# A change to a kernel

A Trainium2 kernel in raw Bass. Each change is traced through the code before it is run; then its result is given, and at the end why.

## The inputs

From the reference program:

~~~python
D_MODEL = 1024
BATCH = 1
SEQ = 512
DEPTH = 1
MIX_WIDTH = D_MODEL
GMLP_WIDTH = MIX_WIDTH // 2
RWKV_WIDTH = MIX_WIDTH - GMLP_WIDTH
HEAD_DIM = 64
GMLP_HEADS = GMLP_WIDTH // HEAD_DIM
RWKV_HEADS = RWKV_WIDTH // HEAD_DIM
CHUNK = 128
DECAY_LORA = 32
ICLR_LORA = 32
GATE_LORA = 96
RWKV_PROJ = 3 * RWKV_WIDTH + DECAY_LORA + ICLR_LORA + GATE_LORA
IN_WIDTH = 2 * GMLP_WIDTH + RWKV_PROJ
N_GROUPS = 4
EXPERTS_PER_GROUP = 8
N_EXPERTS = N_GROUPS * EXPERTS_PER_GROUP
TOP_K = 2
EXPERT_HIDDEN = 512
MOE_BLOCK = 128
RMS_EPS = 1e-6
LN_EPS = 1e-5
GN_EPS = 64e-5
DEPTH_2 = 2
PLE_DIM = 256
N_EVEN = (DEPTH_2 + 1) // 2
N_ODD = DEPTH_2 // 2
SSD_HEADS = 16
SSD_HEAD_DIM = 64
SSD_INNER = SSD_HEADS * SSD_HEAD_DIM
SSD_GROUPS = 2
SSD_HPG = SSD_HEADS // SSD_GROUPS
SSD_STATE = 128
SSD_CONV = 4
SSD_CHUNK = 128
SSD_XBC = SSD_INNER + 2 * SSD_GROUPS * SSD_STATE
SC_DIM = 1024
SC_CONV = 3
MIX_IN = SSD_INNER + SSD_XBC + SSD_HEADS + 3 * SC_DIM
MIX_OUT = SSD_INNER + SC_DIM
def setup_inputs(seed=0):
    out = dict(first_inputs(seed))
    for name, value in second_inputs(seed + 1).items():
        if name != "x":
            out[name + "_2"] = value
    return out
def setup_inputs(seed=0):
    import zlib
    import numpy as np
    out = dict(_drawn_inputs(seed))
    spreads = {}
    factors = {'ada_b': 4.974,
     'norm1_g': 3.462,
     'gmlp_ln_w': 7.621,
     'gmlp_ln_b': 29.05,
     'gmlp_bs': 3.46,
     'rwkv_w2': 6.962,
     'rwkv_a0': 2.727,
     'rwkv_k_k': 26.138,
     'rwkv_k_a': 5.449,
     'rwkv_gn_w': 27.071,
     'rwkv_gn_b': 46.335,
     'norm2_g': 3.524,
     'router_group_b': 8.0,
     'router_expert_b': 22.628,
     'ssd_conv_b_2': 8.0,
     'ssd_d_2': 4.399,
     'ssd_norm_w_2': 29.595,
     'b_qkv_2': 8.0,
     'attn_sinks_2': 8.0,
     'b_o_2': 5.052,
     'b_ple_gate_2': 8.0}
    for name, (base, spread) in spreads.items():
        noise = np.random.default_rng([zlib.crc32(name.encode()), seed]).standard_normal(out[name].shape)
        drawn = base * np.exp(spread * noise) if base else spread * noise
        out[name] = jnp.asarray(drawn.astype(out[name].dtype))
    for name, factor in factors.items():
        out[name] = (out[name] * factor).astype(out[name].dtype)
    return out
~~~

## The kernel

This version passes the check below. Parts that the changes do not touch are left out, as marked.

~~~python
from contextlib import ExitStack
import numpy as np
import concourse.bass as bass
from concourse import mybir
ALU = mybir.AluOpType
ACT = mybir.ActivationFunctionType
AX = mybir.AxisListType
F32 = mybir.dt.float32
I32 = mybir.dt.int32
F32R = mybir.dt.float32r
P = 128
SEQ = 512
# ... lines 13 to 15 left out
HD = 64
LEVELS = 7
RAW = 4
RING = 8
UNIT = 2048
# ... lines 21 to 44 left out
FAST_AT = 3 * UNIT
# ... lines 46 to 49 left out
Q_CHANNELS = np.array([h * HD + d for h in Q_HEADS for d in range(HD)])
# ... lines 51 to 59 left out
def rows(w, k0, nk, cols):
    w = np.asarray(w)[k0 * P:(k0 + nk) * P][:, cols]
# ... lines 62 to 67 stand in the diff
    ("c", 8, lambda a: chan(a["c"])), ("ada_b", 48, lambda a: chan(a["ada_b"][0])),
    ("norm1_g", 8, lambda a: chan(a["norm1_g"][0])), ("norm2_g", 8, lambda a: chan(a["norm2_g"][0])),
    ("final_g", 8, lambda a: chan(a["final_norm_g"])),
] + [(n, -(-(hi - lo) // P), lambda a, lo=lo, hi=hi: chan(a["rwkv_mu"][0][lo:hi])) for n, lo, hi in MU] + [
# ... lines 72 to 74 left out
] + [
    ("conv_w", 48, lambda a: np.concatenate([chan(a["ssd_conv_w_2"][0][t]) for t in range(4)], 1)),
    ("conv_b", 12, lambda a: chan(a["ssd_conv_b_2"][0])),
    ("sc_w", 24, lambda a: np.concatenate([chan(a["sc_conv_w_2"][0][t]) for t in range(3)], 1)),
    ("d_skip", 8, lambda a: chan(np.repeat(np.asarray(a["ssd_d_2"][0]), HD))),
# ... lines 80 to 119 left out
def dense_plan():
# ... lines 121 to 145 left out
        mat(("sc_ch", j), "w_in_mix_2", 0,
            np.r_[3600 + P * j:3728 + P * j, 4624 + P * j:4752 + P * j])
# ... lines 148 to 154 stand in the diff
    for j, h in ((0, 1), (1, 1), (0, 0), (1, 0), (2, 1), (2, 0), (3, 1), (3, 0)):
        mat(("mix_out", j), "w_out_mix_2", 0, cols(256 * j, 256 * j + 256), 8 * h)
# ... lines 157 to 182 left out
PLAN, N_FIRST = dense_plan()
SPLIT_UNITS = [i for i, p in enumerate(PLAN) if p[0][0] not in ("ada",)]
SPLIT_NO = {i: n for n, i in enumerate(SPLIT_UNITS)}
# ... lines 186 to 188 left out
FAST = [i for i, p in enumerate(PLAN) if p[0][0] == "gu" and p[0][2] >= PLAIN_GU]
FAST_NO = {u: i for i, u in enumerate(FAST)}
N_FAST = len(FAST) // 2
# ... lines 192 to 194 left out
def raw_plan():
    slot, use, before = ([None] * len(PLAN) for _ in range(3))
    last, uses = [None] * RAW, [0] * RAW
# ... lines 198 to 209 left out
RAW_SLOT, RAW_USE, RAW_BEFORE = raw_plan()
# ... lines 211 to 225 left out
LAST = PAIRS - 1
# ... lines 227 to 234 left out
GROUPS = [q for g in dict.fromkeys(p[0] for p in PLAN)
          if g[0] != "ada" and not (g[0] == "gu" and g[2] >= PLAIN_GU)
          for q in ([(*g, h) for h in range({"zv": 2, "ple_w": 4}[g[0]])] if g[0] in ("zv", "ple_w") else [g])]
GROUP_NO = {g: i for i, g in enumerate(GROUPS)}
LAST_GROUP = ("ple_g", 1, 3)
MIX_ORDER = (0, 3, 1, 2)
def aux_plan():
# ... lines 242 to 257 left out
        a += two("xt", d, 6) + [("gns", d - 1), ("gg", d - 1), ("mo", d, 1)]
    a += [("gnm", 3), ("gnv", 3), ("gg", 3), ("gns", 3)]
# ... lines 260 to 269 stand in the diff
            a += [("lnm", which, layer), ("lnv", which, layer), ("lnb", which, layer)]
    return a
AUX = aux_plan()
AUX_NO = {name: i for i, name in enumerate(AUX)}
assert len(AUX_NO) == len(AUX)
# ... lines 275 to 295 left out
        self.eng, self.sem, self.n = eng, sem, 0
# ... lines 297 to 302 left out
def build(nc, x_t, params, w_dense, p_t, w_moe, out_t, stop=None):
    ctx = ExitStack()
    with ctx:
# ... lines 306 to 310 left out
        sem = Named(nc, ctx)
# ... lines 312 to 317 left out
        reset = sb("reset", SEQ)
# ... lines 319 to 323 left out
        psD = ctx.enter_context(nc.psum_tensor("psD", [P, 2, 2, 512], F32))
        psA = ctx.enter_context(nc.psum_tensor("psA", [P, 4, 512], F32))
        ident, ones, blk = (masks[:, P * i:P * i + P] for i in range(3))
        strict_u = masks[:, 3 * P:4 * P]
        pair = masks[:, 3 * P:5 * P].rearrange("p (a t) -> p a t", a=2)
        level = [masks[:, (5 + i) * P:(6 + i) * P] for i in range(LEVELS)]
        FOUR = gain[:, 28:29]
        def pc(name, j=None, n=1):
            lo, w = PCOL[name]
            return par[:, lo:lo + w] if j is None else par[:, lo + j:lo + j + n]
        def flat(lo, n):
            return arena[:, lo:lo + n]
# ... lines 336 to 358 left out
        def ring_of(u, nk, nco):
            lo = RAW_SLOT[u] * UNIT
            return ring[:, lo:lo + nk * nco].rearrange("p (k n) -> p k n", k=nk)
        def bank(name):
            return psA[:, AUX_NO[name] % 4, :]
# ... lines 364 to 367 left out
        def ready(eng, name):
            eng.wait_ge(sem("aux_ready"), AUX_NO[name] + 1)
        def freed(name):
            return sem(f"aux_free{AUX_NO[name] % 4}")
        def group_ready(eng, group):
            eng.wait_ge(sem("units_done"), last_unit(("zv",) if group[0] == "zv" else group) + 1)
        def group_freed(group):
            return sem(f"pair_free{GROUP_NO[group] % 2}")
        def loaded(eng, u):
            eng.wait_ge(sem(f"ring_full{RAW_SLOT[u]}"), 16 * RAW_USE[u])
        def fast_parts(at, n):
            lo = at - FAST_AT
            return [fast_r[:, lo + i * n:lo + i * n + n] for i in range(2)]
        def parts_of(u, nk, nco):
# ... lines 382 to 386 left out
            lo = 2 * (SPLIT_NO[u] % 2) * UNIT
            return [ring_r[:, lo + UNIT * i:lo + UNIT * i + nk * nco].rearrange("p (k n) -> p k n", k=nk)
                    for i in range(2)]
        def area_r(lo, tiles):
            if (lo, tiles) not in rounded:
                rounded[lo, tiles] = nc.alloc_sbuf_tensor_at(f"rounded{lo}_{tiles}", [P, tiles * SEQ], F32R,
                                                             offset=arena_at + 4 * lo)
            return rounded[lo, tiles][:, :].rearrange("p (k t) -> p k t", k=tiles)
        def parts(hi, lo, tiles):
            return area_r(hi, tiles), area_r(lo, tiles)
# ... lines 397 to 444 left out
        def two_banks(name):
            at = AUX_NO[name] % 4
# ... lines 447 to 451 left out
            return INV_T[32 * b:32 * b + 32].rearrange("p (o c j i) -> p o c j i", o=2, c=NCH, j=4)[:, :, c]
        FILLED_XI = [(32, 64, 0, 32), (96, P, 64, 96)]
# ... lines 454 to 460 stand in the diff
        idx = ints[:, 0:BLOCKS]
        over_i = ints[:, 36:37 + MAX_OVER]
# ... lines 463 to 470 left out
        def take_small(n, *shape):
            lo = at[0]
            at[0] += n
            v = msmall[:, lo:lo + n]
# ... lines 475 to 514 left out
        YS = [flat(12800, 1024), flat(13824, 512)]
# ... lines 516 to 575 left out
        def token_rows_on_chip(eng):
            for n in range(4):
                eng.wait_ge(sem(f"aux_free{n}"), (AUX_NO[("ht", 3, 1)] - n) // 4 + 1)
        def moe_sync(sp_, load_dense):
# ... lines 580 to 601 left out
            with sp_.If(n_over > 0):
                sp_.wait_ge(sem("m_used"), len(BLOCK_ORDER))
                for b in range(MAX_OVER):
                    ex = sp_.value_load(over_i[0:1, b:b + 1], min_val=0, max_val=N_EXP - 1)
                    for j in range(6):
                        if j == 4:
                            sp_.wait_ge(sem("o_pe"), b * 4 + 2)
                        dst, src = expert_unit(bass.ds(ex, 1), j, over_tile(j))
                        sp_.dma_start(dst, src).then_inc(sem("o_weights"), 16)
# ... lines 611 to 713 left out
        def moe_act(act, step, root, ahead, x_hi):
# ... lines 715 to 723 left out
            act.activation(GE, GD, ACT.Exp).then_inc(sem("logit_exp"), 1)
            for m in range(4):
                if m == 2:
                    act.wait_ge(sem("logit_diff"), 2)
                    act.activation(E2, E2, ACT.Exp).then_inc(sem("logit_exp"), 1)
                for h in range(2):
                    n_ = ("ht", m, h)
                    ready(act, n_)
                    act.activation(HT[:, m, 512 * h:512 * h + 512], bank(n_), ACT.Copy).then_inc(freed(n_), 1)
                    act.wait_ge(freed(n_), AUX_NO[n_] // 4 + 1)
                act.dma_start(token_rows[P * m:P * m + P, :], HT[:, m, :]).then_inc(sem("rows_out"), 16)
            def take_rows(name):
                filled_in(act, name)
                act.activation(fill_target(name), fill_source(name), ACT.Copy).then_inc(taken(name), 1)
# ... lines 738 to 743 left out
            def y_copy(p):
# ... lines 745 to 749 left out
                dst = YL if p == LAST else YS[0]
                act.activation(dst.rearrange("p (h n) -> p h n", h=2), y_banks, ACT.Copy).then_inc(sem("y_copied"), 1)
# ... lines 752 to 799 left out
        def moe_vector(dve, step, take, inv_sqrt, ahead, x_lo, by_token):
# ... lines 801 to 867 left out
            def one_hots(table, lo, n, rows_):
                step(dve.tensor_tensor(table, bc(IOTA[:, lo:lo + n], [P, 8, n], 1), bc(BLK, [P, 8, n], 2), ALU.is_equal))
                step(dve.tensor_tensor(table, table, bc(PAIR, [P, 8, n], 2), ALU.mult))
                for h in range(2):
                    hs_ = slice(4 * h, 4 * h + 4)
# ... lines 873 to 1030 left out
            for k in range(4):
                dve.nop().then_inc(freed(("comb", k)), 1)
# ... lines 1033 to 1042 left out
        def moe_tensor(pe, aux, filled, dense, colsum, product, keep_clock, spread):
# ... lines 1044 to 1101 left out
            for n in range(2):
                pe.wait_ge(sem(f"pair_free{n}"), sum(1 for g in GROUPS[:GROUP_NO[("w_out", 3)] + 1]
# ... lines 1104 to 1132 left out
            def gate_up_block(j, p):
# ... lines 1134 to 1137 left out
                first, last = j == 0, j == 3
# ... lines 1139 to 1201 left out
            for n in range(4):
                pe.wait_ge(sem(f"aux_free{n}"), (AUX_NO[("idx",)] - n) // 4 + 1)
# ... lines 1204 to 1286 left out
            for k in range(4):
                filled(pe.nop())
# ... lines 1289 to 1305 stand in the diff
        Z_P = parts(18432, 27648, 8)
        YS_HI = [area_r(lo, n)[:, k, :] for lo, n in ((18432, 8), (22528, 6), (31744, 2)) for k in range(n)]
        YS_LO = area_r(4096, 16)
        X_P = parts(4096, 8192, 8)
        SUM_P = [v.rearrange("p a t -> p (a t)") for v in parts(12288, 16384, 8)]
        HID_P = parts(20480, 26624, HS)
# ... lines 1312 to 1314 left out
        CB = [area(lo, 4)[:, :, 256:512] for lo in (4096, 8192)]
# ... lines 1316 to 1318 left out
        SIG, PT_P = area(12288, 8), parts(13312, 14336, 2)
# ... lines 1320 to 1371 left out
        def raw_quarters(s, i, n=1):
            lo = RAW_SLOT[FAST[s]] * UNIT
# ... lines 1374 to 1388 left out
        def second_pool(pool, step):
            def mean_part(n):
                partial_sum(pool, step, [X[:, k, :] for k in range(6)], ln_part(n), "x_res", KT * n)
            def weight_sums(s):
# ... lines 1393 to 1397 left out
                pool.tensor_tensor(block_pair(S13), block_pair(raw_quarters(s, 1, 2)),
                                   raw_quarters(s, 0).unsqueeze(1).to_broadcast([P, 2, QUARTER]), ALU.add)\
                    .then_inc(sem("w_sums"), 1)
                if s % N_FAST > 0:
                    pool.wait_ge(sem("pair_lo"), 2 * s)
                pool.wait_ge(sem("w_sums"), 2 * s + 1)
# ... lines 1404 to 1409 stand in the diff
            mean_part(1)
            part_ready(pool, "q", KT - 1)
# ... lines 1412 to 1421 left out
        def second_act(act, step, root, ahead, x_hi):
            for j in range(8):
# ... lines 1424 to 1428 left out
                act.activation(GB[j % 2], dbank(g)[:, 0, :], ACT.Copy).then_inc(sem("sc_c"), 1)
# ... lines 1430 to 1434 left out
            act.activation(DT[2][0:16], DT[1][0:16], ACT.Exp, scale=-1.0).then_inc(sem("dt_exp"), 1)
            act.activation(gain[0:16, 56:57], pc("a_log")[0:16], ACT.Exp).then_inc(sem("dt_exp"), 1)
            for j in range(4):
                ahead.enter(("sc_b", j))
                group_ready(act, ("sc_b", j))
                ahead.leave(("sc_b", j))
# ... lines 1441 to 1447 stand in the diff
                    group_ready(act, g)
# ... lines 1449 to 1468 stand in the diff
                if h >= 4:
                    act.wait_ge(sem("yd"), h // 2 - 1)
                act.activation(CE[h % 4], bank(n_), ACT.Exp)
                for c in range(4):
                    cs = slice(P * c, P * c + P)
                    ins = act.activation(GB[h % 4][:, cs], bank(n_)[:, cs], ACT.Relu, bias=acst[:, c, h:h + 1],
                                         scale=-1.0)
                ins.then_inc(freed(n_), 1)
                act.wait_ge(freed(n_), AUX_NO[n_] // 4 + 1)
                act.activation(GB[h % 4], GB[h % 4], ACT.Exp, scale=-1.0).then_inc(sem("seg_exp"), 1)
            def even_head(h):
                n_ = ("acs", h)
                act.wait_ge(sem("seg"), h // 2 + 1)
                act.activation(CE[h % 4], bank(n_), ACT.Exp).then_inc(freed(n_), 1)
                act.activation(GB[h % 4], GB[h % 4], ACT.Exp).then_inc(sem("seg_exp"), 1)
# ... lines 1484 to 1489 stand in the diff
            for k in range(KT):
                x_hi(Z_P[0][:, k, :], X[:, k, :])
            for j in range(8):
# ... lines 1493 to 1501 left out
                if j == 5:
                    for k in range(8, 16):
                        x_hi(YS_HI[k], YS2[:, k, :])
            for j in range(8):
                act.wait_ge(sem("z_mul"), j + 1)
                act.activation(SQK[:, j, :], YS2[:, j, :], ACT.Square).then_inc(sem("y_sq"), 1)
# ... lines 1508 to 1533 left out
            for layer in range(2):
                if layer == 1:
                    act.wait_ge(sem("att_consts"), 1)
                    act.activation(CONST_R[:, 0:2 * P], BAND, ACT.Copy).then_inc(sem("att_consts"), 1)
                    act.activation(CONST_R[:, 2 * P:3 * P], ident, ACT.Copy).then_inc(sem("att_consts"), 1)
                    ahead.leave(("vv",))
                    for i in range(N_ATT + 4):
# ... lines 1541 to 1555 left out
                        if i < N_ATT:
# ... lines 1557 to 1565 left out
                            act.activation(sink_term, sink_term, ACT.Exp).then_inc(sem("att_moved"), 1)
# ... lines 1567 to 1583 left out
                def pair_hi(s, which):
# ... lines 1585 to 1591 left out
                    act.activation((G13, G24)[which][layer][0], (S13, S24)[which], ACT.Copy).then_inc(sem("pair_hi"), 1)
                def silu(s):
                    act.wait_ge(sem("fast_moved"), 4 * s + 4)
                    cb = CB[s % 2]
                    act.activation(cb[:, 2, :], fast_banks(s)[0][:, 0, 0:256], ACT.Silu)
                    act.activation(cb[:, 3, :], cb[:, 3, :], ACT.Silu).then_inc(sem("fast_silu"), 1)
# ... lines 1598 to 1651 left out
                def ple_copy(h):
# ... lines 1653 to 1656 left out
                    ins.then_inc(group_freed(g), 1)
# ... lines 1658 to 1667 left out
                for j in range(4):
# ... lines 1669 to 1674 left out
                    for b in range(2):
                        if g == LAST_GROUP and b == 1:
                            ins.then_inc(group_freed(g), 1)
# ... lines 1678 to 1680 left out
                    ins.then_inc(group_freed(g), 1)
# ... lines 1682 to 1686 left out
        def second_vector(dve, step, take, inv_sqrt, ahead, x_lo, by_token):
            def done_with(g):
                dve.nop().then_inc(group_freed(g), 1)
            for j in range(8):
# ... lines 1691 to 1695 left out
                dve.tensor_tensor(pr, GB[j % 2], dbank(g)[:, 1, :], ALU.mult).then_inc(sem("sc_prod"), 1)
# ... lines 1697 to 1720 left out
            def softplus_end(x, s_, s2, q_):
# ... lines 1722 to 1725 left out
                step(dve.scalar_tensor_tensor(q_, q_, 2.0, x, ALU.mult, ALU.add))
                dve.wait_ge(sem("dt_exp"), 2)
# ... lines 1728 to 1734 stand in the diff
                                       last.unsqueeze(1).to_broadcast([16, 16, 4]), ALU.mult))
                dve.nop().then_inc(sem("acs_ready"), 1)
            def decays():
# ... lines 1738 to 1740 left out
                take(n_, dve.tensor_copy(DTT, bank(n_)[:, 64:128]))
                n_ = ("last",)
                ready(dve, n_)
                step(dve.tensor_copy(DEC, bank(n_)[:, 0:64]))
                take(n_, dve.tensor_tensor(dee, bank(n_)[:, 0:64].rearrange("p (h c) -> p c h", h=16), acst, ALU.subtract))
                dve.nop().then_inc(sem("last_in"), 1)
            for j in range(8):
# ... lines 1748 to 1751 left out
                step(dve.tensor_tensor(YS2[:, 8 + j, :], YS2[:, 8 + j, :], dbank(g)[:, j % 2, :], ALU.mult))
# ... lines 1753 to 1755 left out
                if j == 1:
                    middle = softplus_start()
# ... lines 1758 to 1769 stand in the diff
                dve.nop().then_inc(sem("conv_b"), 1)
# ... lines 1771 to 1813 stand in the diff
                                         ALU.mult, ALU.add).then_inc(sem("yd_taken"), 1)
            def head_start(h):
                n_ = ("acs", h)
# ... lines 1817 to 1819 left out
                for c in range(4):
                    cs, at_s = slice(P * c, P * c + P), acst[:, c, h:h + 1]
                    ins = dve.tensor_scalar(GB[h % 4][:, cs], bank(n_)[:, cs], at_s, at_s, ALU.min, ALU.subtract)
# ... lines 1823 to 1836 stand in the diff
            ahead.leave(("z", 0))
            def ys_lo(j):
                part_hi_ready(dve, "ys", j)
                dve.tensor_tensor(YS_LO[:, j, :], YS2[:, j, :], YS_HI[j], ALU.subtract)\
                   .then_inc(sem("x_lo"), 1)
            for j in range(8):
# ... lines 1843 to 1848 left out
                dve.tensor_tensor(YS2[:, j, :], YS2[:, j, :], ZT[j % 4], ALU.mult).then_inc(sem("z_mul"), 1)
# ... lines 1850 to 1865 left out
            def layer_norm(n):
# ... lines 1867 to 1873 left out
                dve.nop().then_inc(freed(m_), 1)
# ... lines 1875 to 1881 left out
                for k in range(KT + 1):
# ... lines 1883 to 1885 left out
                    if k >= 1:
                        part_hi_ready(dve, (("gu", "ple")[n % 2], layer), k - 1)
                        dve.scalar_tensor_tensor(X_P[1][:, k - 1, :], X[:, k - 1, :],
                                                 pc(f"ln_{which}_b", 8 * layer + k - 1), X_P[0][:, k - 1, :],
                                                 ALU.add, ALU.subtract).then_inc(sem("x_lo"), 1)
                dve.wait_ge(sem("ln_s"), KT * (n + 1))
                dve.nop().then_inc(freed(b_), 1)
# ... lines 1893 to 1912 left out
            for layer in range(2):
# ... lines 1914 to 1921 left out
                def input_sums():
# ... lines 1923 to 1925 left out
                    dve.tensor_tensor(t1, xq[0][0], xq[0][1], ALU.subtract).then_inc(sem("x_sums"), 1)
                    dve.wait_ge(sem("x_sums"), 4 * layer + 1)
                    dve.scalar_tensor_tensor(t2, t1, -1.0, xq[1][1], ALU.mult, ALU.subtract).then_inc(sem("x_sums"), 1)
                    dve.tensor_tensor(t3, xq[1][1], xq[0][1], ALU.subtract).then_inc(sem("x_sums"), 1)
                    dve.wait_ge(sem("x_sums"), 4 * layer + 2)
                    dve.scalar_tensor_tensor(t4, t2, -1.0, xq[1][0], ALU.mult, ALU.subtract).then_inc(sem("x_sums"), 1)
                    for i in range(4):
# ... lines 1933 to 1936 left out
                        cs = slice(1024 * i, 1024 * i + 1024)
                        dve.tensor_tensor(SUM_P[1][:, cs], SUMS[i], SUM_P[0][:, cs], ALU.subtract)\
                           .then_inc(sem("x_lo"), 1)
                def pair_lo(s, which):
                    dve.wait_ge(sem("pair_hi"), 2 * s + which + 1)
                    hi, lo_ = (G13, G24)[which][layer]
                    dve.tensor_tensor(lo_, (S13, S24)[which], hi, ALU.subtract).then_inc(sem("pair_lo"), 1)
                def early_sums(s):
# ... lines 1945 to 1947 left out
                    dve.tensor_tensor(cb[:, 1, :], dc[:, 1, 0:256], cb[:, 2, :], ALU.add).then_inc(sem("fast_moved"), 1)
                    fast_done(dve, s, 3)
                    dve.wait_ge(sem("fast_moved"), 4 * s + 1)
                    dve.tensor_tensor(cb[:, 1, :], dc[:, 0, 0:256], cb[:, 1, :], ALU.add).then_inc(sem("fast_moved"), 1)
# ... lines 1952 to 1963 left out
                def hidden(s):
                    cb = CB[s % 2]
# ... lines 1966 to 1968 left out
                def hidden_lo(s):
# ... lines 1970 to 1972 left out
                    dve.tensor_tensor(lo_, CB[s % 2][:, 0:2, :], hi, ALU.subtract).then_inc(sem("x_lo"), 1)
# ... lines 1974 to 2025 left out
                for j in range(4):
                    g = ("ple_g", layer, j)
                    ahead.enter(g)
                    dve.wait_ge(group_freed(g), GROUP_NO[g] // 2 + 1)
                    if j == 0:
                        dve.wait_ge(sem("ln_x"), KT * (2 * layer + 2))
                    for k in (2 * j, 2 * j + 1):
                        if g == LAST_GROUP and k % 2 == 1:
                            dve.nop().then_inc(sem("result"), 1)
                            dve.wait_ge(group_freed(g), GROUP_NO[g] // 2 + 2)
# ... lines 2036 to 2096 left out
        def second_tensor(pe, aux, filled, dense, colsum, weights, product, tile_of, spread_stat, keep_clock):
            xr = tile_of(X0_P)
            for j in range(8):
                dense(("sc_ch", j), xr, at="x0" if j == 0 else None)
            dense(("dt",), xr, (16,))
            for j in range(4):
                dense(("sc_b", j), xr)
            pe.wait_ge(sem("acs_ready"), 1)
            out = aux(("da_t",))
            for c in range(4):
                cs = slice(P * c, P * c + P)
                pe.transpose(out[:, 16 * c:16 * c + 16], DT[7][0:16, cs], ident[0:16, 0:16])
# ... lines 2109 to 2171 stand in the diff
                dense(("z", j), tile_of(Z_P), at="z" if j == 1 else None)
            def mix_out(j, part, at=None):
                dense(("mix_out", j), lambda k: (YS_HI[k], YS_LO[:, k, :]), at=at, order=lambda k: (k + 8) % 16,
# ... lines 2175 to 2184 left out
            xr = tile_of(X_P)
# ... lines 2186 to 2221 left out
            def seven_products(s, run):
# ... lines 2223 to 2239 left out
                before = [("gu", layer, j) for j in range(2)] if run[0] % N_FAST == 0 else [("down", layer, 0, j) for j in (2, 3)]
                if s % N_FAST == 0:
                    n_ = ("lnb", "mix", layer)
                    pe.wait_ge(freed(n_), AUX_NO[n_] // 4 + 1)
                elif at_ == 0:
                    g = ("down", layer, 0, 0)
                    pe.wait_ge(group_freed(g), GROUP_NO[g] // 2 + 1)
# ... lines 2247 to 2249 left out
                else:
                    pe.wait_ge(group_freed(before[0]), GROUP_NO[before[0]] // 2 + 1)
                pe.wait_ge(sem("w_lo"), SPLIT_NO[FAST[s]] + 1)
                counted(fast(ab[:, 0, :], own, A11, tokens(0, 0), True))
                if at_ == 1:
                    pe.wait_ge(group_freed(before[1]), GROUP_NO[before[1]] // 2 + 1)
# ... lines 2256 to 2366 left out
        def _(sp_):
            sp_.dma_start(XF, x_t).then_inc(sem("x_in"), 16)
            sp_.dma_start(par[:, :], params).then_inc(sem("par_in"), 16)
            def load(i):
                _, nk, nco, _ = PLAN[i]
                slot, before = RAW_SLOT[i], RAW_BEFORE[i]
                if before is not None:
                    if before in SPLIT_NO:
                        sp_.wait_ge(sem("w_lo"), SPLIT_NO[before] + 1)
                    else:
                        sp_.wait_ge(sem("units_done"), before + 1)
                    if before in FAST_NO:
                        sp_.wait_ge(sem("w_sums"), 2 * FAST_NO[before] + 2)
# ... lines 2380 to 2384 left out
                lo = slot * UNIT
# ... lines 2386 to 2409 left out
        def _(pool):
# ... lines 2411 to 2457 left out
            for d in range(1, NCH):
# ... lines 2459 to 2466 left out
                if d == 1:
                    pool.wait_ge(sem("gm2_in"), 16)
                    pool.wait_ge(freed(("mo", 0, 0)), AUX_NO[("mo", 0, 0)] // 4 + 1)
# ... lines 2470 to 2655 left out
        def _(dve):
# ... lines 2657 to 2670 left out
            def take(name, ins):
                ins.then_inc(freed(name), 1)
                dve.wait_ge(freed(name), AUX_NO[name] // 4 + 1)
# ... lines 2674 to 2696 left out
            lo = PCOL["mu_r"][0]
# ... lines 2698 to 2703 left out
            def normed(tiles):
                for k in tiles:
                    ins = dve.tensor_tensor(H[:, k, :], X[:, k, :], small[:, :], ALU.mult)
# ... lines 2707 to 2873 left out
            def columns(c, i):
                n_ = ("mo", c, i)
                ready(dve, n_)
                lo = 16 + 8 * c + 4 * i
# ... lines 2878 to 3018 left out
        def _(pe):
            done_aux = [0]
            def aux(name):
                n = done_aux[0]
                assert AUX[n] == name, (AUX[n], name)
                done_aux[0] += 1
                if n >= 4:
                    pe.wait_ge(sem(f"aux_free{n % 4}"), n // 4)
                return psA[:, n % 4, :]
            def filled(mm):
                mm.then_inc(sem("aux_ready"), 1)
# ... lines 3030 to 3037 left out
            def keep_clock(bank_, n):
                for _ in range(n):
                    pe.matmul(bank_, ones, masks[:, 0:SEQ], start=True, stop=True)
            def dense(group, rhs, widths=(P, P), at=None, order=lambda k: k, part=None, half_done=None):
                n = GROUP_NO[group]
                if n >= 2 and part != 1:
                    pe.wait_ge(sem(f"pair_free{n % 2}"), n // 2)
                if part != 1:
                    keep_clock(dbank(group)[:, 0, :], WARM.get(at, 0))
                units = UNITS_OF[group]
                k0, total = 0, sum(nk for _, nk, _ in units)
                for i, (u, nk, nco) in enumerate(units):
                    if part is not None and i != part:
                        k0 += nk
                        continue
                    w = weights(u, nk, nco)
                    offs = [sum(widths[:b]) for b in range(len(widths))]
                    def column(b, k):
                        off, width = offs[b], widths[b]
                        return product(dbank(group)[0:width, b, :], [v[:, k, off:off + width] for v in w],
                                       rhs(order(k0 + k)), k0 + k == 0, k0 + k == total - 1)
                    if at is not None:
                        for k in range(nk):
                            part_ready(pe, at, order(k0 + k))
                            for b in range(len(widths)):
                                mm = column(b, k)
                    else:
                        for b in range(len(widths)):
                            for k in range(nk):
                                mm = column(b, k)
                            if b == 0 and half_done is not None:
                                mm.then_inc(sem(half_done), 1)
                    mm.then_inc(sem("units_done"), 1)
                    k0 += nk
# ... lines 3072 to 3260 left out
            def y(c):
# ... lines 3262 to 3265 left out
                for h in range(8):
                    j, hp = h // 2, slice(HD * (h % 2), HD * (h % 2) + HD)
                    o_ = out[hp, P * j:P * j + P]
# ... lines 3269 to 3420 left out
def kernel(**inputs):
# ... lines 3422 to 3424 left out
    dense = np.zeros((len(PLAN) + 2, P, UNIT), np.float32)
# ... lines 3426 to 3443 left out
~~~

## The check

Each version is built for the chip and then run in the instruction-level simulator with its race detector on. The run must end, and the outputs must be finite and agree with the reference within bounds. A version can fail by a data race, a semaphore race, a deadlock, NaN or inf, wrong values, a read of memory that it has not written, or a refusal by the build. The simulator fills memory that was never written with NaN and refuses most reads of bytes that still belong to an earlier tile.

## Change 1, to the kernel above

~~~diff
--- before.py
+++ after.py
@@ -62,6 +62,8 @@
     return w.reshape(nk, P, -1).transpose(1, 0, 2)
 def quarters(first, second, columns):
     return np.stack([rows(w, k0, 4, columns) for w, k0 in ((second, 0), (second, 4), (first, 0), (first, 4))], 1)
+XBC_ORDER = (4, 5, 0, 1, 2, 3)
+XBC_TILES = [2 * j + b for j in XBC_ORDER for b in range(2)]
 MU = [("mu_r", 0, 512), ("mu_k", 512, 1024), ("mu_v", 1024, 1536), ("mu_xwa", 1536, 1600),
       ("mu_xg", 1600, 1696)]
 PARAMS = [
@@ -148,7 +150,7 @@
     mat(("dt",), "w_in_mix_2", 0, cols(2560, 2576))
     for j in range(4):
         mat(("sc_b", j), "w_in_mix_2", 0, cols(2576 + 256 * j, 2832 + 256 * j))
-    for j in range(6):
+    for j in XBC_ORDER:
         mat(("xbc", j), "w_in_mix_2", 0, cols(1024 + 256 * j, 1280 + 256 * j))
     for j in range(4):
         mat(("z", j), "w_in_mix_2", 0, cols(256 * j, 256 * j + 256))
@@ -260,10 +262,9 @@
     a += [("ss", 2), ("sb", 2), ("lg",), ("lt",)] + [("ht", m, h) for m in range(4) for h in range(2)] + [("rank",), ("idx",)]
     a += [("comb", k) for k in range(4)]
     a += [("da_t",), ("last",)]
-    a += [("bct", c) for c in range(4)] + [("xst", c, h) for c in range(4) for h in range(2)]
-    a += [("cb", g) for g in range(2)]
-    a += [("stt", c, g) for c in range(3) for g in range(2)]
-    a += [("acs", h) for h in range(16)]
+    a += [("bct", c) for c in range(4)] + [("cb", g) for g in range(2)] + [("acs", h) for h in range(4)]
+    a += [("xst", c, 0) for c in range(4)] + [("stt", c, 0) for c in range(3)] + [("xst", c, 1) for c in range(4)]
+    a += [("acs", h) for h in range(4, 10)] + [("stt", c, 1) for c in range(3)] + [("acs", h) for h in range(10, 16)]
     a += [("gss", g) for g in range(2)]
     for layer in range(2):
         for which in ("mix", "ffn"):
@@ -454,7 +455,7 @@
         FILLED_XT = [(0, 32, 32, 64), (64, 96, 96, P), (0, 64, 64, P)]
         SIDE, OVER = PAIRS, PAIRS + SIDE_SLOTS
         BLOCKS = OVER + MAX_OVER
-        X0_P = parts(14336, 27648, 8)
+        X0_P = parts(14336, 18432, 8)
         token_rows = nc.dram_tensor("token_rows", (SEQ, D), F32, kind="Internal").ap()
         pair_rows = nc.dram_tensor("pair_rows", (2 * SEQ, D), F32, kind="Internal").ap()
         ints = nc.alloc_sbuf_tensor_at("ints", [P, 112], I32, offset=at_byte[0])
@@ -1289,17 +1290,20 @@
         YS2, BC = area(4096, 16), area(12288, 4)
         XDT = flat(14336, 4096).rearrange("p (c n) -> p c n", c=4)
         HIN = [flat(18432 + 1024 * c, 1024) for c in range(3)]
-        DT = [flat(21504 + 512 * i, 512) for i in range(8)]
-        SELH = flat(21504, 2048).rearrange("p (h t) -> p h t", h=16)
+        DT = [flat(27648 + 512 * i, 512) for i in range(8)]
+        SELH = area_r(22528, 4).rearrange("p k t -> p (k t)").rearrange("p (h t) -> p h t", h=16)
+        ACS_P, ACS_ROWS = area_r(24576, 1)[:, 0, :], flat(24576, 512)
         GB = [flat(25600 + 512 * i, 512) for i in range(4)]
         CE = [flat(27648 + 512 * i, 512) for i in range(4)]
         CBM = [flat(29696 + 512 * g, 512) for g in range(2)]
         BTOK = flat(30720, 1024).rearrange("p (c g n) -> p c g n", c=4, g=2)
-        XDE = [flat(lo, 1024) for lo in (31744, 23552)]
+        XDE_TILE = [flat(lo, 512) for lo in (21504, 22016, 31744, 32256)]
+        def xde(c, g):
+            return XDE_TILE[c if g == 0 else (3, 0, 1)[c]]
         ACST, DTT, DEC, DEE = (flat(32768 + 64 * i, 64) for i in range(4))
         acst, dtt, dee = (t.rearrange("p (c h) -> p c h", c=4) for t in (ACST, DTT, DEE))
         dec = DEC.rearrange("p (h c) -> p h c", h=16)
-        YD = [psD[:, GROUP_NO[("xbc", 5)] % 2, b, :] for b in range(2)]
+        YD = [psD[:, GROUP_NO[("xbc", XBC_ORDER[-1])] % 2, b, :] for b in range(2)]
         ZT = [GB[0], GB[1], GB[2], GB[3]]
         SQ = flat(14336, 4096)
         SQK = area(14336, 8)
@@ -1404,6 +1408,20 @@
                 step(pool.tensor_tensor(S24[:, 0:QUARTER], S13[:, 0:QUARTER], raw_quarters(s, 2), ALU.add))
                 pool.tensor_tensor(S24[:, QUARTER:2 * QUARTER], S24[:, 0:QUARTER], raw_quarters(s, 3), ALU.add)\
                     .then_inc(sem("w_sums"), 1)
+            def odd_head(h):
+                pool.wait_ge(sem("seg_exp"), h)
+                pool.tensor_tensor(CE[h % 4], CE[h % 4], BC[:, 2 + h // 8, :], ALU.mult).then_inc(sem("head_ce"), 1)
+            odd_head(1)
+            odd_head(3)
+            last = ("xst", 3, 1)
+            pool.wait_ge(freed(last), AUX_NO[last] // 4 + 1)
+            ready(pool, ("stt", 2, 0))
+            for c in range(3):
+                pool.tensor_tensor(xde(c, 1).rearrange("p (h v) -> p h v", h=8),
+                                   XDT[:, c, 512:1024].rearrange("p (h v) -> p h v", h=8),
+                                   dee[:, c, 8:16].unsqueeze(2).to_broadcast([P, 8, HD]), ALU.mult).then_inc(sem("xde"), 1)
+            for h in range(5, 16, 2):
+                odd_head(h)
             mean_part(0)
             for s in range(N_FAST):
                 weight_sums(s)
@@ -1441,7 +1459,7 @@
             act.wait_ge(sem("last_in"), 1)
             act.activation(DEE, DEE, ACT.Exp).then_inc(sem("last_exp"), 1)
             act.activation(DEC, DEC, ACT.Exp).then_inc(sem("last_exp"), 1)
-            for q in range(12):
+            for i, q in enumerate(XBC_TILES):
                 g, b = ("xbc", q // 2), q % 2
                 if b == 0:
                     ahead.enter(g)
@@ -1449,20 +1467,20 @@
                 dst = YS2[:, q, :] if q < 8 else BC[:, q - 8, :]
                 act.activation(dst, dbank(g)[:, b, :], ACT.Identity, scale=pc("conv_w", 36 + q),
                                bias=pc("conv_b", q)).then_inc(sem("conv_a"), 1)
-                act.wait_ge(sem("conv_b"), q + 1)
+                act.wait_ge(sem("conv_b"), i + 1)
                 act.activation(dst, dst, ACT.Silu).then_inc(sem("xbc_done"), 1)
                 if b == 1:
                     ahead.leave(g)
-            for c in range(4):
-                n_ = ("bct", c)
-                ready(act, n_)
-                act.activation(BTOK[:, c].rearrange("p g n -> p (g n)"), bank(n_)[:, 0:256], ACT.Copy)\
-                   .then_inc(freed(n_), 1)
-            for g in range(2):
+                if q == 1:
+                    for c in range(4):
+                        n_ = ("bct", c)
+                        ready(act, n_)
+                        act.activation(BTOK[:, c].rearrange("p g n -> p (g n)"), bank(n_)[:, 0:256], ACT.Copy)\
+                           .then_inc(freed(n_), 1)
+            def first_state(g):
                 n_ = ("stt", 0, g)
                 ready(act, n_)
                 act.activation(HIN[0][:, 512 * g:512 * g + 512], bank(n_), ACT.Copy).then_inc(freed(n_), 1)
-            step(act.activation(CE[3][:, 0:1], DTT[:, 0:1], ACT.Exp))
             def odd_head(h):
                 n_ = ("acs", h)
                 ready(act, n_)
@@ -1484,6 +1502,10 @@
             for h in range(0, 16, 2):
                 odd_head(h + 1)
                 even_head(h)
+                if h == 2:
+                    first_state(0)
+                if h == 8:
+                    first_state(1)
                 if h == 12:
                     ahead.leave(("z", 0))
             act.wait_ge(sem("yd"), 8)
@@ -1728,7 +1750,11 @@
                 da, acs = DT[6][0:16], DT[7][0:16]
                 step(dve.tensor_scalar(da, q_, gain[0:16, 56:57], -1.0, ALU.mult, ALU.mult))
                 step(dve.tensor_tensor_scan(acs, reset[0:16, :], da, 0.0, ALU.mult, ALU.add))
-                step(dve.tensor_copy(SELH[0:16], ident[0:16, 0:16].unsqueeze(2).to_broadcast([16, 16, P])))
+                step(dve.tensor_copy(SELH[0:32], ident[0:32, 0:16].unsqueeze(2).to_broadcast([32, 16, P])))
+                step(dve.tensor_copy(SELH[32:48], ident[32:48, 32:48].unsqueeze(2).to_broadcast([16, 16, P])))
+                step(dve.memset(ACS_ROWS[0:32], 0.0))
+                step(dve.tensor_copy(ACS_P[0:16], acs))
+                step(dve.tensor_tensor(ACS_P[32:48], acs, ACS_P[0:16], ALU.subtract))
                 last = acs.rearrange("h (c t) -> h c t", c=4)[:, :, P - 1]
                 dl = DT[6][0:16, 0:64].rearrange("p (h c) -> p h c", h=16)
                 step(dve.tensor_tensor(dl, ident[0:16, 0:16].unsqueeze(2).to_broadcast([16, 16, 4]),
@@ -1758,12 +1784,12 @@
                 elif j == 3:
                     softplus_end(*middle)
             decays()
-            for q in range(12):
+            for i, q in enumerate(XBC_TILES):
                 g, b = ("xbc", q // 2), q % 2
                 dst = YS2[:, q, :] if q < 8 else BC[:, q - 8, :]
                 if b == 0:
                     ahead.enter(g)
-                dve.wait_ge(sem("conv_a"), q + 1)
+                dve.wait_ge(sem("conv_a"), i + 1)
                 for t in (1, 2, 3):
                     step(dve.scalar_tensor_tensor(dst[:, t:SEQ], dbank(g)[:, b, 0:SEQ - t],
                                                   pc("conv_w", 12 * (3 - t) + q), dst[:, t:SEQ], ALU.mult, ALU.add))
@@ -1771,43 +1797,34 @@
                 if b == 1:
                     done_with(g)
                     ahead.leave(g)
-            for c in range(4):
-                for h in range(2):
-                    n_ = ("xst", c, h)
+                if q == 1:
+                    for n in range(2):
+                        n_ = ("cb", n)
+                        ready(dve, n_)
+                        take(n_, dve.tensor_tensor(CBM[n].rearrange("p (c t) -> p c t", c=4),
+                                                   bank(n_).rearrange("p (c t) -> p c t", c=4),
+                                                   pair[:, 1, :].unsqueeze(1).to_broadcast([P, 4, P]), ALU.mult))
+            dve.wait_ge(sem("last_exp"), 2)
+            def values(g):
+                for c in range(4):
+                    n_ = ("xst", c, g)
                     ready(dve, n_)
                     take(n_, dve.tensor_tensor(
-                        XDT[:, c, 512 * h:512 * h + 512].rearrange("p (h v) -> p h v", h=8),
+                        XDT[:, c, 512 * g:512 * g + 512].rearrange("p (h v) -> p h v", h=8),
                         bank(n_).rearrange("p (h v) -> p h v", h=8),
-                        dtt[:, c, 8 * h:8 * h + 8].unsqueeze(2).to_broadcast([P, 8, HD]), ALU.mult))
-            for g in range(2):
-                n_ = ("cb", g)
-                ready(dve, n_)
-                take(n_, dve.tensor_tensor(CBM[g].rearrange("p (c t) -> p c t", c=4),
-                                           bank(n_).rearrange("p (c t) -> p c t", c=4),
-                                           pair[:, 1, :].unsqueeze(1).to_broadcast([P, 4, P]), ALU.mult))
-            dve.wait_ge(sem("last_exp"), 2)
-            def scaled_rows(c):
-                if c == 2:
-                    ready(dve, ("stt", 0, 1))
-                dve.tensor_tensor(XDE[c % 2].rearrange("p (h v) -> p h v", h=16),
-                                  XDT[:, c, :].rearrange("p (h v) -> p h v", h=16),
-                                  dee[:, c, :].unsqueeze(2).to_broadcast([P, 16, HD]), ALU.mult)\
-                   .then_inc(sem("xde"), 1)
-            for c in range(3):
-                scaled_rows(c)
-            for c in (1, 2):
-                for g in range(2):
+                        dtt[:, c, 8 * g:8 * g + 8].unsqueeze(2).to_broadcast([P, 8, HD]), ALU.mult))
+            def states(g):
+                hs_ = slice(512 * g, 512 * g + 512)
+                first = ("stt", 0, g)
+                dve.wait_ge(freed(first), AUX_NO[first] // 4 + 1)
+                for c in (1, 2):
                     n_ = ("stt", c, g)
-                    hs_ = slice(512 * g, 512 * g + 512)
-                    if c == 1:
-                        first = ("stt", 0, g)
-                        dve.wait_ge(freed(first), AUX_NO[first] // 4 + 1)
                     step(dve.tensor_tensor(HIN[c][:, hs_].rearrange("p (h v) -> p h v", h=8),
                                            HIN[c - 1][:, hs_].rearrange("p (h v) -> p h v", h=8),
                                            dec[:, 8 * g:8 * g + 8, c:c + 1].to_broadcast([P, 8, HD]), ALU.mult))
                     ready(dve, n_)
                     take(n_, dve.tensor_tensor(HIN[c][:, hs_], HIN[c][:, hs_], bank(n_), ALU.add))
-            dve.nop().then_inc(sem("hin"), 1)
+                dve.nop().then_inc(sem("hin"), 1)
             def head_out(j):
                 dve.wait_ge(sem("yd"), j + 1)
                 dve.scalar_tensor_tensor(YS2[:, j, :], YS2[:, j, :], pc("d_skip", j), YD[j % 2],
@@ -1823,14 +1840,29 @@
                 ins.then_inc(sem("seg"), 1)
             def head_end(h):
                 dve.wait_ge(sem("seg_exp"), h if h % 2 == 1 else h + 2)
-                dve.tensor_tensor(CE[h % 4], CE[h % 4], BC[:, 2 + h // 8, :], ALU.mult).then_inc(sem("head_ce"), 1)
+                if h % 2 == 0:
+                    step(dve.tensor_tensor(CE[h % 4], CE[h % 4], BC[:, 2 + h // 8, :], ALU.mult))
                 dve.tensor_tensor(GB[h % 4], GB[h % 4], CBM[h // 8], ALU.mult).then_inc(sem("head_g"), 1)
-            for h in range(0, 16, 2):
+            def head_pair(h):
                 head_start(h)
                 head_end(h + 1)
                 head_end(h)
-                if h >= 2:
-                    head_out(h // 2 - 1)
+            head_pair(0)
+            head_pair(2)
+            values(0)
+            for c in range(3):
+                dve.tensor_tensor(xde(c, 0).rearrange("p (h v) -> p h v", h=8),
+                                  XDT[:, c, 0:512].rearrange("p (h v) -> p h v", h=8),
+                                  dee[:, c, 0:8].unsqueeze(2).to_broadcast([P, 8, HD]), ALU.mult).then_inc(sem("xde"), 1)
+            states(0)
+            values(1)
+            for h in range(4, 16, 2):
+                head_pair(h)
+                if h == 4:
+                    head_out(0)
+                if h == 8:
+                    states(1)
+                head_out(h // 2 - 1)
             head_out(7)
             for k in range(KT):
                 x_lo("z", k, Z_P, X[:, k, :])
@@ -2109,63 +2141,79 @@
                 mm = pe.transpose(out[:, 64 + 16 * c:80 + 16 * c], DT[5][0:16, cs], ident[0:16, 0:16])
             filled(mm)
             filled(pe.matmul(aux(("last",))[:, 0:64], ones[0:16, :], DT[6][0:16, 0:64], start=True, stop=True))
-            for j in range(6):
+            for j in XBC_ORDER[0:3]:
                 dense(("xbc", j), xr)
-            dense(("z", 0), xr)
-            pe.wait_ge(sem("xbc_done"), 12)
+            pe.wait_ge(sem("xbc_done"), 4)
             for c in range(4):
                 out = aux(("bct", c))
                 for g in range(2):
                     mm = pe.transpose(out[:, P * g:P * g + P], BC[:, g, P * c:P * c + P], ident)
                 filled(mm)
-            for c in range(4):
-                for h in range(2):
-                    out = aux(("xst", c, h))
-                    for k in range(4):
-                        mm = pe.transpose(out[:, P * k:P * k + P], YS2[:, 4 * h + k, P * c:P * c + P], ident)
-                    filled(mm)
             for g in range(2):
                 out = aux(("cb", g))
                 for c in range(4):
                     cs = slice(P * c, P * c + P)
                     mm = pe.matmul(out[:, cs], BC[:, g, cs], BC[:, 2 + g, cs], start=True, stop=True)
                 filled(mm)
-            for c in range(4):
-                n_ = ("bct", c)
-                pe.wait_ge(freed(n_), AUX_NO[n_] // 4 + 1)
-            def chunk_states(c):
-                pe.wait_ge(sem("xde"), c + 1)
-                for g in range(2):
-                    filled(pe.matmul(aux(("stt", c, g)), BTOK[:, c, g, :], XDE[c % 2][:, 512 * g:512 * g + 512],
-                                     start=True, stop=True))
-            pe.wait_ge(group_freed(("xbc", 5)), GROUP_NO[("xbc", 5)] // 2 + 1)
-            keep_clock(YD[0], 2)
-            for c in range(3):
-                chunk_states(c)
+            for j in XBC_ORDER[3:6]:
+                dense(("xbc", j), xr)
             def spread(h):
-                filled(pe.matmul(aux(("acs", h)), SELH[0:16, h, :], DT[7][0:16, :], start=True, stop=True))
+                filled(pe.matmul(aux(("acs", h)), SELH[0:48, h, :], ACS_P[0:48], start=True, stop=True))
+            def rows_of(g):
+                for c in range(4):
+                    out = aux(("xst", c, g))
+                    for k in range(4):
+                        mm = pe.transpose(out[:, P * k:P * k + P], YS2[:, 4 * g + k, P * c:P * c + P], ident)
+                    filled(mm)
+            def chunk_states(g):
+                if g == 0:
+                    for c in range(4):
+                        n_ = ("bct", c)
+                        pe.wait_ge(freed(n_), AUX_NO[n_] // 4 + 1)
+                for c in range(3):
+                    pe.wait_ge(sem("xde"), 3 * g + c + 1)
+                    filled(pe.matmul(aux(("stt", c, g)), BTOK[:, c, g, :], xde(c, g), start=True, stop=True))
+            def within(j, c, stop_):
+                for o_ in range(2):
+                    h, cs = 2 * j + o_, slice(P * c, P * c + P)
+                    mm = pe.matmul(YD[j % 2][HD * o_:HD * o_ + HD, cs], XDT[:, c, HD * h:HD * h + HD], GB[h % 4][:, cs],
+                                   start=True, stop=stop_)
+                return mm
+            def before(j, c):
+                for o_ in range(2):
+                    h, cs = 2 * j + o_, slice(P * c, P * c + P)
+                    mm = pe.matmul(YD[j % 2][HD * o_:HD * o_ + HD, cs], HIN[c - 1][:, HD * h:HD * h + HD],
+                                   CE[h % 4][:, cs], start=False, stop=True)
+                return mm
             for h in range(4):
                 spread(h)
-            keep_clock(YD[0], 2)
-            pe.wait_ge(sem("hin"), 1)
+            dense(("z", 0), xr)
+            pe.wait_ge(sem("xbc_done"), 12)
+            rows_of(0)
+            pe.wait_ge(group_freed(("xbc", XBC_ORDER[-1])), GROUP_NO[("xbc", XBC_ORDER[-1])] // 2 + 1)
+            last = ("xst", 3, 0)
+            pe.wait_ge(freed(last), AUX_NO[last] // 4 + 1)
+            chunk_states(0)
+            rows_of(1)
             for j in range(8):
+                if j == 3:
+                    chunk_states(1)
                 for h in (2 * j + 4, 2 * j + 5):
                     if h < 16:
                         spread(h)
-                out = YD[j % 2]
                 if j >= 2:
                     pe.wait_ge(sem("yd_taken"), j - 1)
-                pe.wait_ge(sem("head_ce"), 2 * j + 2)
+                if j == 4:
+                    last = ("xst", 3, 1)
+                    pe.wait_ge(freed(last), AUX_NO[last] // 4 + 1)
                 pe.wait_ge(sem("head_g"), 2 * j + 2)
-                for o_ in range(2):
-                    h = 2 * j + o_
-                    for c in range(4):
-                        cs = slice(P * c, P * c + P)
-                        dst = out[HD * o_:HD * o_ + HD, cs]
-                        mm = pe.matmul(dst, XDT[:, c, HD * h:HD * h + HD], GB[h % 4][:, cs], start=True, stop=(c == 0))
-                        if c > 0:
-                            mm = pe.matmul(dst, HIN[c - 1][:, HD * h:HD * h + HD], CE[h % 4][:, cs],
-                                           start=False, stop=True)
+                for c in range(4):
+                    within(j, c, c == 0)
+                    if c == 0:
+                        pe.wait_ge(sem("hin"), 1 + j // 4)
+                        pe.wait_ge(sem("head_ce"), j + 1)
+                    else:
+                        mm = before(j, c)
                 mm.then_inc(sem("yd"), 1)
             pe.wait_ge(sem("yd_taken"), 8)
             for j in range(1, 4):
~~~

### Trace

1. Hunks, in order.
- `XBC_ORDER = (4, 5, 0, 1, 2, 3)` and `XBC_TILES`, giving q = 8,9,10,11,0,1,...,7. The plan emits the xbc groups in that order.
- AUX order: bct, cb, acs 0-3, xst half 0, stt half 0, xst half 1, acs 4-9, stt half 1, acs 10-15.
- `X0_P` low half moves from 27648 to 18432.
- DT moves to 27648. SELH becomes an F32R view at 22528. New are `ACS_P`/`ACS_ROWS` at 24576 and four 512-wide XDE tiles. YD follows the last xbc group.
- Pool gains `odd_head` (`head_ce`) and the half-1 `xde` products.
- Act: tile loop by index, bct copies at q == 1, `first_state` moved among the heads, a one-column Exp removed.
- Vector: split acs rows, cb at q == 1, `values`, `states`, `head_pair`.
- Tensor: reordered, `within`/`before`, K = 48 spread, `keep_clock` calls removed.

2. Does PE's order meet `assert AUX[n] == name`? Number da_t 0, last 1, bct 2-5, cb 6-7, acs0-3 8-11, xst(c,0) 12-15, stt(c,0) 16-18, xst(c,1) 19-22, acs4-9 23-28, stt(c,1) 29-31, acs10-15 32-37. PE runs bct, cb, `spread(0..3)`, `rows_of(0)`, `chunk_states(0)`, `rows_of(1)`. Then j = 0,1,2 spread 4-9, j = 3 does `chunk_states(1)` and 10,11, and j = 4,5 do 12-15. The lists agree.

3. xbc counts. `conv_a`, `conv_b` and `xbc_done` now go by i. PE's `xbc_done` 4 covers q = 8..11, exactly BC[:,0..3], which bct and cb read. YS2 tiles are read in `rows_of`, after `xbc_done` 12.

4. Is there a cycle near q == 1? PE issues groups 4, 5, 0 and then bct; cb0 (6) needs bct0 (2) freed by act at i = 5. Act needs `conv_b` 6, which vector posts before its own wait for cb. Group 0 is already issued. `ahead.leave(g)` precedes the bct block. The ring has two split buffers (`SPLIT_NO[u] % 2`), so xbc 2 needs only xbc 0 done, and that precedes bct on PE. The body of `ahead` is left out; a two-deep ring cannot ask for xbc 3 there without overwriting xbc 1. No cycle is visible.

5. First heads. acs0 (8) needs bct2 freed and acs2 (10) needs cb0 freed; both are. Act's `odd_head(1)`, `even_head(0)`, `odd_head(3)`, `even_head(2)` bring `seg_exp` to 1..4. Vector's `head_pair(0)` waits 1 then 2. xst(0,0) (12) needs acs0 freed, done by `even_head(0)`. `values(0)` then frees 12-15, `xde` reaches 3, and stt 16-18 fill. Act's `first_state(0)` follows h == 2 and needs nothing later. xst(1,1) (20) needs 16 freed by act; 21 and 22 need 17 and 18 freed by `states(0)`. `values(1)` comes after that. This closes.

6. Middle trip, the most likely cycle: j = 3. stt(2,1) is 31 and needs 27, acs8, freed by act's `even_head(8)`.
- Before it, act's `odd_head(9)` waits `yd` 3, which is j = 2 finished.
- `even_head(8)` waits `seg` 5, from vector's `head_start(8)`, after `head_out(2)` (`yd` 3).
- j = 2 needs `yd_taken` 1 (`head_out(0)` at h == 4), `head_g` 6 and `head_ce` 3 (pool's `odd_head(5)`).
- Pool reaches that after its xde products, which wait only for xst(3,1) freed and stt(2,0) ready.

Vector's `states(1)` at h == 8 waits `first_state(1)`, which act does after `even_head(8)`. acs11 (33) needs stt(0,1) freed, by that same copy. j = 3 needs `yd_taken` 2, `head_g` 8 and `head_ce` 4, all prior.

7. Last trips. j = 4: 34 and 35 need 30 and 31 freed by `states(1)`; `hin` 2 comes from the same; `yd_taken` 3 and `head_g` 10 are met. j = 5 needs acs10 and acs11 freed; act waited `yd` 4 for them. `head_out` runs 0, 1..6, 7, eight in all, so the `yd_taken` 8 wait is met. The GB reuse wait in `head_start` is in left-out lines; act's `odd_head(h+1)` carries the same `yd` wait.

8. Semaphore sharing. `head_ce` is now incremented by pool alone; j+1 odd heads are wanted and delivered in order. Even CE uses `step` before `head_g`, and PE waits `head_g` 2j+2. `xde` has two incrementers: pool's start after `ready(pool, ("stt", 2, 0))`, which itself needed `xde` 3. The increments are ordered.

9. Overwrites. X0_P spans 14336..22528, read through `dense(("z", 0), xr)`. XDT, HIN and XDE tiles 0 and 1 are written only after an xst fill, which follows z 0 on PE; the Trainium skill says matmuls complete in program order. DT[4..7] become CBM and BTOK: both are written after cb or bct is ready, which follows PE's transposes of DT[5] and DT[7]. DT[0..3] become CE after acs1 is ready. SELH (22528..24576), ACS_P (to 25088) and GB (25600) are disjoint. Pool's half-1 tiles are 3, 0, 1; tiles 0 and 1 are free once stt(2,0) is ready.

10. New operands. SELH[0:32] takes `ident[0:32, 0:16]`: identity, then zeros. Rows 32-47 take the diagonal block. ACS rows 0-31 are zeroed, 0-15 get the rounded value, 32-47 the remainder; both inputs of the subtraction start at partition 0. All 48 rows are written, and the product adds high and low parts, so values hold. Rows 16-31 come from an F32 memset read as F32R; zero is exact, and whether a builder check dislikes the producer's type is not shown.

11. PSUM. Are two accumulation groups interleaved in `within`/`before`? o_ = 0 writes partitions 0-63 and o_ = 1 writes 64-127. The Trainium skill's PSUM page makes a first matmul clear bits by bank and quadrant, so the o_ = 1 start leaves o_ = 0's bits. Each `before(j, c)` follows its own start with no other start in that quadrant. Columns of earlier c are already complete. YD sits on xbc 3's pair, waited free, and z 0 sits on the other.

12. Pool operands are all SBUF. Pool reads CE after `seg_exp` h, BC is covered through act's wait for bct, and dee through vector's `last_exp` wait. `weight_sums` is merely delayed.

13. One open place: X0's low half is now written at 18432..22528 at the end of the first layer, whose arena users are left out. Nothing printed shows a live tile there.

14. Forecast: no fault is found in the printed lines. The riskiest access is the third half-1 state fill, needing acs8 freed; `act.wait_ge(sem("seg"), h // 2 + 1)`, fed by `head_start(8)` before `states(1)`, closes it. The remaining risk is the unseen arena use at 18432, which would be a race. A pass is expected.

Verdict before the run: it passes the check (chance of passing: 77 in 100).

### Result

The version read memory that it had not written, or went out of bounds.

~~~text
RuntimeError: Attempt to read data for sbuf tensor rounded24576_1_67 (id: 24) accessed memory that's potentially conflicting with
  - arena_57 (line 311, 
~~~

## Trying a fix

Step 10 saw that rows 16 to 31 "come from an F32 memset read as F32R", but took a zero value as enough. `rounded24576_1` is `ACS_P`; the conflicting `arena` owns `ACS_ROWS`, whose memset wrote those rows last. The message is cut after line 311. The zeros must be written through `ACS_P`.

~~~diff
--- before.py
+++ after.py
@@ -1293,5 +1293,5 @@
         DT = [flat(27648 + 512 * i, 512) for i in range(8)]
         SELH = area_r(22528, 4).rearrange("p k t -> p (k t)").rearrange("p (h t) -> p h t", h=16)
-        ACS_P, ACS_ROWS = area_r(24576, 1)[:, 0, :], flat(24576, 512)
+        ACS_P = area_r(24576, 1)[:, 0, :]
         GB = [flat(25600 + 512 * i, 512) for i in range(4)]
         CE = [flat(27648 + 512 * i, 512) for i in range(4)]
@@ -1753,5 +1753,5 @@
                 step(dve.tensor_copy(SELH[0:32], ident[0:32, 0:16].unsqueeze(2).to_broadcast([32, 16, P])))
                 step(dve.tensor_copy(SELH[32:48], ident[32:48, 32:48].unsqueeze(2).to_broadcast([16, 16, P])))
-                step(dve.memset(ACS_ROWS[0:32], 0.0))
+                step(dve.tensor_copy(ACS_P[0:32], ident[0:32, 32:33].to_broadcast([32, SEQ])))
                 step(dve.tensor_copy(ACS_P[0:16], acs))
                 step(dve.tensor_tensor(ACS_P[32:48], acs, ACS_P[0:16], ALU.subtract))
~~~

Column 32 of `ident` is zero in rows 0 to 31, so the broadcast copy writes exact zeros through the tensor that `spread` reads. Rows 0 to 15 and 32 to 47 are then filled through the same view, so all 48 rows belong to it. No count changes. The remaining risks are faults behind this read: the unseen users of the arena at 18432, and the reuse of `GB[0]` by `head_start(4)`, whose wait likely stands in a left-out line. A pass is likely. Chance of passing: 80 in 100.

The patched version passed the check.

The run confirms that 48 rows written through `ACS_P` satisfy the check; the patched version was not run on a chip. The patch only quiets the check: the same zeros reach the same bytes as before, under another tensor's name. A broadcast copy takes the place of the memset under the same `step`, so no wait is added, and no part of the change is given up. The wait for `GB[0]` that the forecast placed in a left-out line is a guess, though no race was reported there.

## Why change 1 failed

The check refuses most reads of bytes that still belong to another tensor, the matmul's read in `spread` included, and the memset through `arena` did not hand rows 16 to 31 to `ACS_P`, although the addresses are the same. Before the change, `SELH[0:16]` and `DT[7][0:16]` were written and read as `flat` slices of one arena, 16 rows each, with no padding rows. By their use, `step` (its body is left out) and `acs_ready` order the zeros before PE, and zero is exact in either type.

On a chip. Only the checker objects to this; by the code and the pages no harm to the result on a chip follows (not run).

The trace in hindsight. Step 10 went wrong. It says "All 48 rows are written" and asks only whether "a builder check dislikes the producer's type". It counted physical bytes and did not ask under which tensor's name each row was last written, although `area_r` calls `nc.alloc_sbuf_tensor_at`, which makes a separate tensor over the arena.

Step 14 repeats the miss: it finds no fault in the printed lines, though both the memset and the read are printed, and it leaves only the arena at 18432 as a risk. The open place of step 13, the move to 18432, stands unchanged in the patched version, which passed, so it did not cause this failure. The counts in steps 2 to 7 agree with the printed loops.

To carry over. When a change reads a tensor that is allocated over an arena, list for all the bytes it reads the last writer and the tensor name it used, padding rows included. In this checker a write through the arena, a zero fill included, does not count as a write of the overlaid tensor.
